# A change to a kernel

A Trainium2 kernel in raw Bass. Each change is traced through the code before it is run; then its result is given, and at the end why.

## The inputs

From the reference program:

~~~python
D_MODEL = 1024
BATCH = 1
SEQ = 512
DEPTH = 2
MIX_WIDTH = D_MODEL
CONV_WIDTH = MIX_WIDTH // 2
CONV_GROUPS = 8
CONV_K = 3
RET_HEADS = 4
RET_WIDTH = MIX_WIDTH - CONV_WIDTH
RET_HEAD_DIM = RET_WIDTH // RET_HEADS
CHUNK = 128
D_FF = 4 * D_MODEL
ROPE_BASE = 10000.0
EPS = 1e-6
N_MOD = 6
IN_SIZES = (CONV_WIDTH, CONV_WIDTH, CONV_WIDTH, RET_WIDTH, RET_WIDTH, RET_WIDTH, RET_WIDTH)
IN_COLS = sum(IN_SIZES)
IN_SPLITS = [int(s) for s in np.cumsum(IN_SIZES)[:-1]]
kernel_name = "hybrid_shortconv_retention_adaln_trunk"
_drawn_inputs = setup_inputs
def setup_inputs(seed: int = 0) -> dict:
    key = jax.random.key(seed)
    ks = jax.random.split(key, 14)
    f32 = jnp.float32
    x = jax.random.normal(ks[0], (BATCH, SEQ, D_MODEL), f32)
    c = jax.random.normal(ks[1], (BATCH, D_MODEL), f32)
    norm1_g = 1.0 + 0.05 * jax.random.normal(ks[2], (DEPTH, D_MODEL), f32)
    w_in = jax.random.normal(ks[3], (DEPTH, D_MODEL, IN_COLS), f32) * D_MODEL ** -0.5
    conv_w = jax.random.normal(ks[4], (DEPTH, CONV_K, CONV_WIDTH), f32) * CONV_K ** -0.5
    ret_norm_g = 1.0 + 0.05 * jax.random.normal(ks[5], (DEPTH, RET_WIDTH), f32)
    w_out = jax.random.normal(ks[6], (DEPTH, MIX_WIDTH, D_MODEL), f32) * MIX_WIDTH ** -0.5
    norm2_g = 1.0 + 0.05 * jax.random.normal(ks[7], (DEPTH, D_MODEL), f32)
    w_up = jax.random.normal(ks[8], (DEPTH, D_MODEL, D_FF), f32) * D_MODEL ** -0.5
    w_down = jax.random.normal(ks[9], (DEPTH, D_FF, D_MODEL), f32) * D_FF ** -0.5
    w_ada = jax.random.normal(ks[10], (DEPTH, D_MODEL, N_MOD * D_MODEL), f32) * (0.5 * D_MODEL ** -0.5)
    b_ada = 0.02 * jax.random.normal(ks[11], (DEPTH, N_MOD * D_MODEL), f32)
    final_g = 1.0 + 0.05 * jax.random.normal(ks[12], (D_MODEL,), f32)
    return {"x": x, "c": c, "norm1_g": norm1_g, "w_in": w_in, "conv_w": conv_w,
            "ret_norm_g": ret_norm_g, "w_out": w_out, "norm2_g": norm2_g,
            "w_up": w_up, "w_down": w_down, "w_ada": w_ada, "b_ada": b_ada,
            "final_g": final_g}
def setup_inputs(seed=0):
    import zlib
    import numpy as np
    out = dict(_drawn_inputs(seed))
    spreads = {}
    factors = {'ret_norm_g': 5.365}
    for name, (base, spread) in spreads.items():
        noise = np.random.default_rng([zlib.crc32(name.encode()), seed]).standard_normal(out[name].shape)
        drawn = base * np.exp(spread * noise) if base else spread * noise
        out[name] = __import__('jax').numpy.asarray(drawn.astype(out[name].dtype))
    for name, factor in factors.items():
        out[name] = (out[name] * factor).astype(out[name].dtype)
    return out
~~~

## The kernel

This version passes the check below. Parts that the changes do not touch are left out, as marked.

~~~python
from contextlib import ExitStack
import concourse.bass as bass
from concourse import mybir
P = 128
D = 1024
T = 512
DEPTH = 2
KT = D // P
HEADS = 4
EPS = 1e-6
SLOTS = 4
UNITS = 100
STEPS = UNITS // SLOTS
MODS = 6 * KT
# ... lines 15 to 20 stand in the diff
FIRST_MODS = 2 * KT
CHUNK = 4
CHUNKS = 4 * KT // CHUNK
PAIRS = 13
EARLY, ADAS = 12, MODS
# ... lines 26 to 28 left out
EA_QK, EA_HEAD, EA_UP, EA_PAIR = 0, 8, 16, 22
EA = EA_PAIR + 3 * PAIRS
ED_HEAD, ED_OUT, ED_DOWN = 0, 8, 20
ED_LAST = ED_DOWN + 7 * KT
ED = ED_LAST + 2 * KT
XS_H, XS_Y, XS_H2, XS_U = 0, 16, 24, 40
XS = 72
C_G1, C_G2, C_CONV, C_RET = 0, 8, 16, 28
PARAMS = 32
M_GATE1, M_SH2, M_SC2, M_GATE2 = range(2 * KT, MODS, KT)
# ... lines 39 to 43 left out
def trunk(nc, xT, c_cols, weights, ada, params, bias, final_g, identity, tables, outT):
    with ExitStack() as ctx:
        def sb(name, shape, dt=F32):
            return ctx.enter_context(nc.sbuf_tensor(name, shape, dt))
        def sem(name):
            return ctx.enter_context(nc.semaphore(name))
        arena_at = -(-nc.sbuf_base // 32) * 32
        arena = sb("arena", [P, 16, D])
        over = [arena_at]
        def view(name, shape, dt=F32):
            size = 4
            for n in shape[1:]:
                size *= n
            t = nc.alloc_sbuf_tensor_at(name, shape, dt, offset=over[0])
            over[0] += size
            assert over[0] <= arena_at + 16 * D * 4
            return t
        u_hi = view("u_hi", [P, 2 * CHUNK, T], F32R)
        u_lo = view("u_lo", [P, 2 * CHUNK, T], F32R)
        t_at = over[0]
        t_hi = view("t_hi", [P, 4, 4, T // 2], F32R)
# ... lines 65 to 70 stand in the diff
        over[0] = t_at + 4 * D * 4
        t_full = view("t_full", [P, 4, 4, T // 2])
        over[0] = arena_at
        y_hi = view("y_hi", [P, KT, T], F32R)
        qk_at = over[0]
        qkT = view("qkT", [P, 2 * HEADS, T])
        v_tok = view("v_tok", [P, HEADS, T])
        conv = view("conv", [P, T])[:]
        cc = view("cc", [P, T])[:]
        k_hi = view("k_hi", [P, T], F32R)
        k_lo = view("k_lo", [P, T], F32R)
        k_last = view("k_last", [P, P])
        vc_lo = view("vc_lo", [P, T], F32R)
        s_T_at = over[0]
        s_T = view("s_T", [P, 1280])
        over[0] = s_T_at
        sT_lo = view("sT_lo", [P, 1280], F32R)
        gr = view("gr", [P, T])
        egr = view("egr", [P, T])
        q_hi = view("q_hi", [P, T], F32R)
        q_lo = view("q_lo", [P, T], F32R)
        osq_hi, osq_lo = q_hi, q_lo
        over[0] = qk_at
# ... lines 94 to 112 left out
        ident = sb("ident", [P, P])
# ... lines 114 to 117 left out
        fin_g = sb("fin_g", [P, KT])
# ... lines 119 to 126 left out
        eps = sb("eps", [P, 1])
        vsum = sb("vsum", [P, HEADS])
        ones = sb("ones", [P, P])
        mean_d = sb("mean_d", [P, 1])
        mean_e = sb("mean_e", [P, P], F32R)
        buf_a = sb("buf_a", [P, 2, T])
        buf_b = sb("buf_b", [P, 2, T])
        ring = [buf_a[:, 0, :], buf_a[:, 1, :], buf_b[:, 0, :], buf_b[:, 1, :]]
        ssum = sb("ssum", [P, T])
        std = sb("std", [P, TOKEN_TILES])
        rstd = sb("rstd", [P, TOKEN_TILES])
        z = sb("z", [P, T + 2])
        ps = ctx.enter_context(nc.psum_tensor("ps", [P, 8, T], F32))
        S_BANK = (4, 5, 6, 6)
# ... lines 141 to 146 stand in the diff
        S1, S2, S3, S4 = range(4)
        T1, T2, T3, T4 = range(4)
        C11, M7, C12, C21 = range(4)
        rinv = ps[:, RMS, :]
        c_row = ps[:, 6:8, :].rearrange("p a t -> p (a t)")
        squared = [ps[:, i, :] for i in range(4)]
        xr = ps[:, STAT, :]
        c_in, par_in, fin_in, rope_in, decay_in = sem("c_in"), sem("par_in"), sem("fin_in"), sem("rope_in"), sem("decay_in")
# ... lines 155 to 170 left out
        evac_act = sem("evac_act")
        evac_dve = sem("evac_dve")
        xs_hi, xs_lo = sem("xs_hi"), sem("xs_lo")
        sq_ready = sem("sq_ready")
        ssum_added = sem("ssum_added")
# ... lines 176 to 181 stand in the diff
        c2_added = sem("c2_added")
        s_raw, s_hi_done, s_split = sem("s_raw"), sem("s_hi_done"), sem("s_split")
        t_raw, t_hi_done, t_split = sem("t_raw"), sem("t_hi_done"), sem("t_split")
        rope_step = sem("rope_step")
        rope_done = sem("rope_done")
# ... lines 187 to 197 left out
        out_ready, out_done = sem("out_ready"), sem("out_done")
# ... lines 199 to 205 left out
        def _(sp):
            def load_weight(l, step, j, free=True):
                u = l * UNITS + step * SLOTS + (SLOTS + j)
                if free:
                    sp.wait_ge(w_lo_done, u + 1)
                sp.dma_start(w_raw[:, j, :], weights[bass.ds(below(u, DEPTH * UNITS), 1), :, :].rearrange("a p n -> p (a n)")
                             ).then_inc(w_in[j], 16)
            def load_ada(b, slot, since):
                sp.wait_ge(ada_done, b + (SLOTS - since + 1))
# ... lines 215 to 222 left out
            sp.dma_start(c_col[:, 0, :], c_cols).then_inc(c_in, 16)
            sp.dma_start(ident[:], identity).then_inc(c_in, 16)
# ... lines 225 to 227 left out
            def load_shift(k):
                sp.dma_start(arena[:, 2 * k, :], ada[2 * k, :, :]).then_inc(sh_in[k], 16)
            def load_scale(k):
                sp.dma_start(arena[:, 2 * k + 1, :], ada[2 * k + 1, :, :]).then_inc(sc_in[k], 16)
            load_x(0)
            sp.dma_start(bia[:], bias).then_inc(par_in, 16)
            sp.dma_start(par[:], params).then_inc(par_in, 16)
# ... lines 235 to 237 left out
            for j in range(SLOTS):
                sp.dma_start(w_raw[:, j, :], weights[j, :, :]).then_inc(w_in[j], 16)
# ... lines 240 to 245 left out
            sp.dma_start(fin_g[:], final_g).then_inc(fin_in, 16)
            sp.wait_ge(w_lo_done, 2 * SLOTS)
            for l in range(DEPTH):
# ... lines 249 to 251 left out
                if l < 1:
                    at = slice(HEADS * T, HEADS * T + 2 * T)
                    sp.dma_start(tab[:, at], tables[:, at]).then_inc(rope_in, 16)
# ... lines 255 to 257 left out
                sp.dma_start(tab[:, at], tables[:, at]).then_inc(decay_in, 16)
# ... lines 259 to 262 left out
                for j in range(SLOTS):
                    load_weight(l, 7, j)
                    if j == 2:
                        sp.wait_ge(o_ps, l * HEADS + HEADS + 1)
# ... lines 267 to 276 left out
                with sp.Fori(0, 3) as i:
                    for q in range(4):
                        def rows():
                            if l < DEPTH - 1:
# ... lines 281 to 283 left out
                        if q < 2:
                            rows()
                        if q == 2:
                            with sp.If(i < 2):
                                rows()
# ... lines 289 to 300 stand in the diff
                out, hi, lo = ps[:, bank, at], hi[:, at], lo[:, at]
                wh, wl = high[:, j, k * P:(k + 1) * P], low[:, j, k * P:(k + 1) * P]
                nc.tensor.matmul(out, wh, hi, start=first, stop=False, skip_group_check=True)
                nc.tensor.matmul(out, wh, lo, start=False, stop=False, skip_group_check=True)
                return nc.tensor.matmul(out, wl, hi, start=False, stop=last, skip_group_check=True)
            def unit(u, j, bank, hi, lo, k0=0, first=True, last=True, high=w_hi, low=w_lo):
                pe.wait_ge(w_lo_done, u + (SLOTS + 1))
                for k in range(KT):
                    mm = three(bank, j, k, hi[:, k0 + k, :], lo[:, k0 + k, :], first and k == 0, last and k == KT - 1,
                               high=high, low=low)
                mm.then_inc(pe_unit, 1)
            def unit_half(j, bank, half, hi, lo, k0=0, first=True, last=True):
                for k in range(KT):
                    mm = three(bank, j, k, hi[:, k0 + k, :], lo[:, k0 + k, :], first and k == 0, last and k == KT - 1,
                               HALVES[half])
                if half:
                    mm.then_inc(pe_unit, 1)
                elif last:
                    mm.then_inc(pe_half, 1)
            def mean_squares(n, half, added, tiles=2):
                pe.wait_ge(ssum_added, added + 2)
                for t in range(half * 2, half * 2 + tiles):
                    mm = nc.tensor.matmul(ps[:, STAT, t:t + 1], ssum[:, t * P:(t + 1) * P], mean_d[:],
                                          start=True, stop=True, skip_group_check=True)
                mm.then_inc(stat_ps, 1)
            def spread(n, half, at):
                pe.wait_ge(norm_r, n * 4 + half * 2)
                nc.tensor.matmul(ps[:, RMS, at], ones[:], ssum[:, at], start=True, stop=True).then_inc(rinv_ps, 1)
# ... lines 329 to 337 left out
            def v_end(k0, tiles, xs=None):
                for units in ((0, 2), (2, 4)):
                    for k in range(k0, KT):
                        if xs is not None and units[0] == 0:
                            pe.wait_ge(xs_lo, xs + (k + 1))
                        for t in tiles:
                            mm = v_tile(k, t, units, False, k == KT - 1, own=xs is not None)
                            if k == KT - 1 and t < 3 and units[0]:
                                mm.then_inc(v_ready, 1)
                    mm.then_inc(pe_unit, 2)
            def v_step(u, xs, n, added):
                for units in ((0, 2), (2, 4)):
                    for j in range(*units):
                        pe.wait_ge(w_lo_done, u + (j + SLOTS + 1))
                    for part in ([0, 1],) if units[0] == 0 else ([0], [1]):
                        for k in range(KT):
                            if units[0] == 0:
                                pe.wait_ge(xs_lo, xs + (k + 1))
                            for t in part:
                                mm = v_tile(k, t, units, units[0] == 0 and k == 0, k == KT - 1, own=True)
                        if units[0]:
                            mm.then_inc(v_ready, 1)
# ... lines 360 to 370 left out
            def first_step(u, xs, n, added):
# ... lines 372 to 384 left out
                for j in (2, 3):
# ... lines 386 to 388 left out
                    if j == 2:
                        pe.wait_ge(xr_ready, n * 16)
                        spread(n, 1, HALVES[1])
# ... lines 392 to 395 left out
                for j in range(SLOTS):
                    for k in range(4, KT):
                        if j == 0:
                            pe.wait_ge(xs_lo, xs + (KT + k + 1))
                        mm = product(1, j, k)
                    mm.then_inc(pe_unit, 1)
            def down(u, u_split, evac, group):
                pe.wait_ge(xs_lo, u_split)
                for j in (2, 3):
                    pe.wait_ge(w_lo_done, u + (j + SLOTS + 1))
                    if j == 2:
                        pe.wait_ge(evac_dve, evac)
                    for m in range(2):
                        for k in range(CHUNK):
# ... lines 410 to 416 stand in the diff
                        pe.wait_ge(evac_dve, evac + (0 if m < 6 else m - 5))
                    if half:
# ... lines 419 to 425 stand in the diff
                        mm.then_inc(pe_half, 1)
            def pair(u, l, p, evac):
                def product(bank, w_high, w_low, high, low, first=False):
                    out = ps[:, bank, HALVES[0]]
                    for k in range(4):
                        wh, wl = w_high[:, k * P:(k + 1) * P], w_low[:, k * P:(k + 1) * P]
                        nc.tensor.matmul(out, wh, high(k), start=first and k == 0, stop=False, skip_group_check=True)
                        nc.tensor.matmul(out, wh, low(k), start=False, stop=False, skip_group_check=True)
                        mm = nc.tensor.matmul(out, wl, high(k), start=False, stop=k == 3, skip_group_check=True)
                    return mm
                def raw(bank, j, part, k0, half, first=False):
                    cols = slice(part * T, (part + 1) * T)
                    return product(bank, w_hi[:, j, cols], w_lo[:, j, cols], lambda k: h_hi[:, k0 + k, HALVES[half]],
                                   lambda k: h_lo[:, k0 + k, HALVES[half]], first)
                def mixed(bank, w_high, w_low, t, first=False):
                    return product(bank, w_high, w_low, lambda k: t_hi[:, t, k, :], lambda k: t_lo[:, t, k, :], first)
                pe.wait_ge(evac_act, evac)
# ... lines 443 to 458 left out
                product(C12, s_hi[:, S4, :], s_lo[:, S4, :], lambda k: h_hi[:, 4 + k, HALVES[1]],
                        lambda k: h_lo[:, 4 + k, HALVES[1]]).then_inc(pe_unit, 2)
# ... lines 461 to 479 left out
            for l in range(DEPTH):
                u0, ea, ed, xs = l * UNITS, l * EA, l * ED, l * XS
# ... lines 482 to 489 left out
                with pe.Fori(0, HEADS) as h:
# ... lines 491 to 496 left out
                    for jt in range(TOKEN_TILES - 1):
# ... lines 498 to 501 left out
                        for i, (k, q) in enumerate(((k_hi, q_hi), (k_hi, q_lo), (k_lo, q_hi))):
                            mm = nc.tensor.matmul(out, k[:, keys], q[:, queries], start=(i == 0), stop=(i == 2),
                                                  skip_group_check=True)
                        if jt != 2:
                            mm.then_inc(s_ps, 1)
                    nc.tensor.matmul(ps[:, S_BANK[3], S_COL[3]:S_COL[3] + P], k_last[:],
                                     qkT[:, bass.ds(h * 2, 1), 3 * P:T].rearrange("p a t -> p (a t)"),
                                     start=False, stop=True, skip_group_check=True).then_inc(s_ps, 1)
# ... lines 510 to 513 left out
                    for jt in range(TOKEN_TILES):
                        pe.wait_ge(sT_split, l * 16 + h * 4 + (jt + 1))
                        keys, decayed = slice(jt * P, (jt + 1) * P), slice(S_AT[jt], S_AT[jt] + T - jt * P)
                        for i, (v, w) in enumerate(((vc_hi, sT_hi), (vc_lo, sT_hi), (vc_hi, sT_lo))):
                            mm = nc.tensor.matmul(ps[:, O, jt * P:T], v[:, keys], w[:, decayed],
                                                  start=(jt == 0 and i == 0), stop=(jt == 3 and i == 2),
                                                  skip_group_check=True)
                    mm.then_inc(o_ps, 1)
                    pe.wait_ge(evac_dve, ed + h * 2 + 1)
# ... lines 523 to 525 left out
                    nc.tensor.matmul(ps[:, STAT, :], mean_e[:], osq_lo[:], start=False, stop=True).then_inc(var_ps, 1)
                    pe.wait_ge(evac_dve, ed + h * 2 + 2)
                    unit(uh + 3, 3, 3, h_hi, h_lo)
                for k0, k1 in ((0, 6), (6, KT)):
                    for j in range(SLOTS):
                        if k0 == 0:
                            pe.wait_ge(w_lo_done, u0 + (U_OUT + j + SLOTS + 1))
                        for k in range(k0, k1):
                            if j == 0:
                                pe.wait_ge(xs_lo, xs + (XS_Y + k + 1))
                            mm = three(j, j, k, y_hi[:, k, :], y_lo[:, k, :], k == 0, k == KT - 1)
                        if k0:
                            mm.then_inc(pe_unit, 1)
                n, added = l * 2 + 1, l * SQ
                for half in range(2):
                    for j in range(SLOTS):
                        if half == 0:
                            pe.wait_ge(w_lo_done, u0 + (U_OUT + SLOTS + j + SLOTS + 1))
                        if half or j >= 2:
                            pe.wait_ge(evac_dve, ed + (2 + ED_OUT + (j + 3 if half else j - 1)))
# ... lines 546 to 548 left out
                        if half and j == 1:
                            spread(n, 0, HALVES[0])
                first_step(u0 + U_UP, xs + XS_H2, n, added + SQ_MIX)
# ... lines 552 to 554 left out
                down(u0 + U_PLAIN, xs + (XS_U + CHUNK), ed + (2 + ED_DOWN), 0)
                pair(u0 + (U_PLAIN + 4), l, 0, ea + EA_PAIR)
                down(u0 + (U_PLAIN + 4), xs + (XS_U + CHUNK), ed + (2 + ED_DOWN + 4), 0)
                with pe.Fori(0, 3) as i:
                    for q in range(4):
                        u = u0 + i * 16 + (U_PAIR + 4 * q)
                        pair(u, l, i * 4 + (q + 1), ea + i * 12 + (EA_PAIR + 3 * q + 3))
                        down(u, xs + i * 8 + (XS_U + 8 + 4 * (q // 2)), ed + i * 16 + (2 + ED_DOWN + 8 + 4 * q),
                             1 - q // 2)
                n, added = l * 2 + 2, l * SQ + SQ_MIX
                pe.wait_ge(evac_act, ea + EA)
                pe.wait_ge(c2_added, l * (2 * PAIRS) + (2 * PAIRS + 4))
                pe.wait_ge(xs_lo, xs + (XS_U + 32))
                for half in range(2):
# ... lines 569 to 584 stand in the diff
                u = l * UNITS + step * SLOTS + (SLOTS + j)
                act.wait_ge(w_in[j], (l * STEPS + step) * 16 + 32)
                act.wait_ge(pe_unit, u + 1)
                nc.scalar.copy(w_hi[:, j, cols], w_raw[:, j, cols]).then_inc(w_hi_done, 1)
            def pe_has(l, u):
# ... lines 590 to 595 left out
            def norm_root(n, half, tiles=2):
                act.wait_ge(stat_ps, n * 2 + half)
                t = slice(half * 2, half * 2 + 2) if tiles == 2 else slice(0, tiles)
                nc.scalar.activation(std[:, t], ps[:, STAT, t], ACT.Sqrt, bias=eps[:, 0:1]).then_inc(norm_std, 1)
            def high(n, which, half, k):
                shift = 2 * k if which == 0 else M_SH2 + k
                act.wait_ge(xr_ready, n * 16 + (half * KT + k - 7))
                nc.scalar.activation(h_hi[:, k, HALVES[half]], (xr_all[:, k, :] if which else ring[k % 4])[:, HALVES[half]],
                                     ACT.Identity,
                                     bias=mod[:, shift:shift + 1]).then_inc(xs_hi, 1)
            def square(added, s, xk, at=WHOLE):
                act.wait_ge(ssum_added, added + s + 1)
                nc.scalar.activation(buf_a[:, s % 2, at], xk, ACT.Square).then_inc(sq_ready, 1)
            def between(l, step, n, which, squares):
                def tiles(*ks):
# ... lines 611 to 632 left out
            nc.scalar.activation(c_col[:, 1, :], c_col[:, 0, :], ACT.Exp, scale=-1.0).then_inc(c_exp, 1)
            act.wait_ge(consts, 1)
            nc.scalar.activation(warm[:], eps[:], ACT.Sqrt)
            nc.scalar.activation(mean_e[:], ones[:], ACT.Copy, scale=1.0 / P).then_inc(mean_ready, 1)
            for m in range(KT):
# ... lines 638 to 640 left out
                nc.scalar.activation(squared[m % 4] if m else ssum[:], x[:, m, :], ACT.Square).then_inc(x_squared, 1)
# ... lines 642 to 648 left out
            def first_shift(k):
# ... lines 650 to 653 left out
                nc.scalar.activation(mod[:, 2 * k:2 * k + 1], sh_sum[:, k:k + 1], ACT.Identity,
                                     bias=bia[:, 2 * k:2 * k + 1]).then_inc(sh_ready, 1)
# ... lines 656 to 664 left out
            act.wait_ge(norm_r, 1)
            for t in range(TOKEN_TILES):
                diag = nc.scalar.activation(ssum[:, t * P:(t + 1) * P], ident[:], ACT.Copy, scale=rstd[:, t:t + 1])
            diag.then_inc(norm_r, 1)
# ... lines 669 to 674 left out
            for l in range(DEPTH):
# ... lines 676 to 686 left out
                if l > 0:
                    act.wait_ge(evac_dve, l * ED + 2)
# ... lines 689 to 707 left out
                with act.Fori(0, HEADS) as h:
# ... lines 709 to 729 left out
                    nc.scalar.activation(buf_a[:, 1, :], ps[:, STAT, :], ACT.Sqrt, bias=eps[:, 0:1]).then_inc(std_ready, 1)
                    with act.If(h < HEADS - 1):
                        qk_high(l, below(h + 1, HEADS))
                    act.wait_ge(evac_dve, l * ED + h * 2 + (ED_HEAD + 4))
# ... lines 734 to 738 left out
                added = l * SQ
                for m in range(SLOTS):
                    split_hi(l, 7, m)
                    act.wait_ge(evac_dve, l * ED + (2 + ED_OUT + m + 1))
                    square(added, m, x[:, m, :])
                def out_square(half, j):
                    act.wait_ge(evac_dve, l * ED + (2 + ED_OUT + (half + 1) * SLOTS + j + 1))
# ... lines 746 to 749 left out
                def relu(tile, bank, j):
                    pe_has(l, j)
                    nc.scalar.activation(buf_a[:, tile % 2, :], ps[:, bank, :], ACT.Relu).then_inc(evac_act, 1)
                def u_square(tile, base, evac):
                    act.wait_ge(evac_act, l * EA + evac)
                    act.wait_ge(xs_lo, l * XS + base + (XS_U + tile - 1))
                    nc.scalar.activation(buf_b[:, tile % 2, :], buf_a[:, tile % 2, :], ACT.Square).then_inc(rsq_ready, 1)
# ... lines 757 to 780 left out
                def pair_step(i, q):
                    p, step = i * 4 + q, i * 4 + (10 + q)
                    evac = i * 12 + (EA_PAIR + 3 * q)
# ... lines 784 to 787 left out
                    nc.scalar.copy(ps[:, C12, HALVES[0]], ps[:, C11, HALVES[0]]).then_inc(pair_copied, 1)
                    pair_has(2)
                    nc.scalar.copy(buf_a[:, 1, HALVES[0]], ps[:, M7, HALVES[0]]).then_inc(pair_copied, 1)
                    pair_has(3)
                    nc.scalar.copy(ps[:, C21, HALVES[0]], ps[:, C12, HALVES[0]]).then_inc(pair_copied, 1)
                    pair_has(4)
                    nc.scalar.activation(buf_a[:, 0, HALVES[0]], ps[:, C11, HALVES[0]], ACT.Relu).then_inc(evac_act, 1)
                    pair_has(5)
                    nc.scalar.copy(buf_a[:, 1, HALVES[1]], ps[:, C12, HALVES[0]]).then_inc(pair_copied, 1)
# ... lines 797 to 811 left out
                    nc.scalar.activation(buf_a[:, 1, :], buf_a[:, 1, :], ACT.Relu).then_inc(evac_act, 1)
# ... lines 813 to 827 left out
                if l < DEPTH - 1:
# ... lines 829 to 831 left out
                        nc.scalar.copy(v_hi[:, j, :], w_raw[:, j, :]).then_inc(w_hi_done, 1)
                added = l * SQ + SQ_MIX
                def down_square(half, m):
                    act.wait_ge(evac_dve, l * ED + (2 + ED_LAST + half * KT + m + 1))
                    square(added, half * KT + m, x[:, m, HALVES[half]], HALVES[half])
# ... lines 837 to 852 stand in the diff
                dve.wait_ge(w_hi_done, l * UNITS + step * SLOTS + (SLOTS + j + 1))
                nc.vector.tensor_tensor(w_lo[:, j, cols], w_raw[:, j, cols], w_hi[:, j, cols].bitcast(F32), ALU.subtract
                                        ).then_inc(w_lo_done, 1)
            def pe_has(l, u):
                dve.wait_ge(pe_unit, l * UNITS + u + (SLOTS + 1))
            def reduce_ada(use, slot, j, pair, by=c_act[:]):
# ... lines 859 to 861 left out
                nc.vector.tensor_tensor_reduce(out=ada_raw[:, slot, :], in0=ada_raw[:, slot, :], in1=by,
                                               scale=1.0, scalar=0.0, op0=ALU.mult, op1=ALU.add,
                                               accum_out=ada_sum[:, j:j + 1]).then_inc(ada_done, 1)
            def add_bias(pair, col):
                dve.wait_ge(ada_done, pair * 2 + (SLOTS + 2))
                nc.vector.tensor_tensor(mod[:, bass.ds(col, 2)], ada_sum[:],
                                        bia[:, bass.ds(below(pair * 2 + FIRST_MODS, DEPTH * MODS, 2), 2)],
                                        ALU.add).then_inc(mod_added, 1)
# ... lines 870 to 886 left out
            def norm_scale(n, half, tiles=2):
                t0 = half * 2 if tiles == 2 else 0
                dve.wait_ge(norm_std, n * 2 + half)
                nc.vector.reciprocal(rstd[:, t0:t0 + tiles], std[:, t0:t0 + tiles]).then_inc(norm_r, 1)
                dve.wait_ge(norm_r, n * 4 + (half * 2 - 1))
                nc.vector.tensor_tensor(ssum[:, t0 * P:(t0 + tiles) * P].rearrange("p (a b) -> p a b", b=P),
# ... lines 893 to 898 stand in the diff
            def product(xs, n, which, half, k):
                if k == 0:
                    dve.wait_ge(gm_ready, n + (KT - 1) + 1)
                    dve.wait_ge(rinv_ps, n * 2 + half)
                if k >= 4 and which == 0:
                    dve.wait_ge(xs_lo, xs + (half * KT + k - 3))
                at = HALVES[half]
                xr_at = xr_all[:, k, at] if which else ring[k % 4][:, at]
                nc.vector.scalar_tensor_tensor(out=xr_at, in0=x[:, k, at], scalar=gm[:, which, k:k + 1],
                                               in1=rinv[:, at], op0=ALU.mult, op1=ALU.mult).then_inc(xr_ready, 1)
            def low(xs, which, half, k):
                shift = 2 * k if which == 0 else M_SH2 + k
                at = HALVES[half]
                dve.wait_ge(xs_hi, xs + (half * KT + k + 1))
                nc.vector.scalar_tensor_tensor(out=h_lo[:, k, at],
                                               in0=xr_all[:, k, at] if which else ring[k % 4][:, at],
                                               scalar=mod[:, shift:shift + 1], in1=h_hi[:, k, at].bitcast(F32),
                                               op0=ALU.add, op1=ALU.subtract).then_inc(xs_lo, 1)
            def between(l, step, xs, n, which, rest):
                def tiles(half, *ks):
# ... lines 919 to 924 left out
                norm_scale(n, 0)
                if which:
                    split_lo(l, step, 0)
                tiles(0, 0, 1)
                rest(1)
                tiles(0, 2, 3, 4)
                rest(2)
                tiles(0, 5, 6)
                rest(3)
                tiles(0, 7, 8)
                dve.wait_ge(w_lo_done, l * UNITS + (step * SLOTS + 2 * SLOTS + 2))
                split_lo(l, step, 2)
# ... lines 937 to 949 stand in the diff
                                        q_hi[:].bitcast(F32), ALU.subtract)
                nc.vector.tensor_tensor(k_lo[:], qkT[:, bass.ds(h * 2 + 1, 1), :].rearrange("p a t -> p (a t)"),
                                        k_hi[:].bitcast(F32), ALU.subtract).then_inc(qk_split, 1)
            def center_v(l, i, t):
# ... lines 954 to 959 left out
                nc.vector.tensor_reduce(vsum[:], vp, AX_X, ALU.add).then_inc(v_summed, 1)
                dve.wait_ge(v_summed, l * TOKEN_TILES + (i + 1))
                nc.vector.scalar_tensor_tensor(
                    out=v_tok[:, :, t * P:(t + 1) * P], in0=vsum[:].unsqueeze(2).to_broadcast([P, HEADS, P]),
                    scalar=-1.0 / P, in1=vp, op0=ALU.mult, op1=ALU.add).then_inc(v_centered, 1)
            def residual(m, bank, gate_col, at=WHOLE):
                xm = x[:, bass.ds(m, 1), at].rearrange("p a t -> p (a t)")
                nc.vector.scalar_tensor_tensor(out=xm, in0=ps[:, bank, at], scalar=mod[:, bass.ds(m + gate_col, 1)],
                                               in1=xm, op0=ALU.mult, op1=ALU.add).then_inc(evac_dve, 1)
            dve.sem_inc(w_lo_done, SLOTS)
            dve.sem_inc(ada_done, SLOTS)
            dve.sem_inc(evac_dve, 2)
# ... lines 972 to 978 left out
            nc.vector.memset(ones[:], 1.0).then_inc(consts, 1)
            dve.wait_ge(c_exp, 1)
            nc.vector.tensor_scalar(c_col[:, 1, :], c_col[:, 1, :], 1.0, None, ALU.add).then_inc(c_step, 1)
            dve.wait_ge(c_step, 1)
            nc.vector.reciprocal(c_col[:, 1, :], c_col[:, 1, :]).then_inc(c_step, 1)
            dve.wait_ge(c_step, 2)
            nc.vector.tensor_tensor(c_col[:, 1, :], c_col[:, 0, :], c_col[:, 1, :], ALU.mult).then_inc(c_step, 1)
# ... lines 986 to 992 left out
            for m in range(1, KT):
                if m == 4:
                    dve.wait_ge(par_in, 32)
                    nc.vector.tensor_scalar(sc_bias[:], bia[:, 1:2 * KT:2], 1.0, None, ALU.add).then_inc(sc_summed, 1)
# ... lines 997 to 1002 left out
            def first_scale(k):
                dve.wait_ge(sc_in[k], 16)
                nc.vector.tensor_tensor_reduce(out=arena[:, 2 * k + 1, :], in0=arena[:, 2 * k + 1, :], in1=c_row,
                                               scale=1.0, scalar=0.0, op0=ALU.mult, op1=ALU.add,
                                               accum_out=sc_sum[:, k:k + 1]).then_inc(sc_summed, 1)
            def first_gain(k):
                dve.wait_ge(sc_summed, k + 2)
                nc.vector.tensor_scalar(gm[:, 0, k:k + 1], sc_sum[:, k:k + 1], sc_bias[:, k:k + 1],
                                        par[:, C_G1 + k:C_G1 + k + 1], ALU.add, ALU.mult).then_inc(gm_ready, 1)
            def first_product(k):
                if k == 0:
                    dve.wait_ge(rinv_ps, 1)
# ... lines 1015 to 1017 left out
                nc.vector.scalar_tensor_tensor(out=xr, in0=x[:, k, :], scalar=gm[:, 0, k:k + 1],
                                               in1=rinv, op0=ALU.mult, op1=ALU.mult).then_inc(xr_ready, 1)
# ... lines 1020 to 1031 left out
            nc.vector.tensor_tensor_reduce(out=arena[:, 0, :], in0=arena[:, 0, :], in1=c_row,
                                           scale=1.0, scalar=0.0, op0=ALU.mult, op1=ALU.add,
                                           accum_out=sh_sum[:, 0:1]).then_inc(sh_summed, 1)
            dve.wait_ge(norm_std, 1)
            nc.vector.reciprocal(rstd[:], std[:]).then_inc(norm_r, 1)
            dve.wait_ge(sh_summed, 1)
            nc.vector.tensor_scalar(mod[:, 0:1], sh_sum[:, 0:1], bia[:, 0:1], None, ALU.add).then_inc(sh_ready, 1)
# ... lines 1039 to 1049 left out
            for l in range(DEPTH):
# ... lines 1051 to 1163 left out
                def t_first():
# ... lines 1165 to 1169 left out
                    for k in range(4):
                        mm = nc.vector.scalar_tensor_tensor(out=t_of(T3, k), in0=xr_all[:, 4 + k, HALVES[1]],
# ... lines 1172 to 1174 left out
                def t_second():
                    for t, of, half, seen in ((T2, T1, 1, 2), (T4, T2, 0, 4)):
                        dve.wait_ge(t_raw, l * 5 + seen)
                        for k in range(4):
                            mm = nc.vector.scalar_tensor_tensor(out=t_of(t, k), in0=xr_all[:, 4 + k, HALVES[half]],
# ... lines 1180 to 1247 left out
                def pair_step(i, q):
# ... lines 1249 to 1286 left out
                    nc.vector.tensor_tensor(buf_a[:, 1, HALVES[0]], buf_a[:, 1, HALVES[0]], ps[:, C21, HALVES[0]],
                                            ALU.add).then_inc(c2_added, 1)
                    nc.vector.tensor_tensor(buf_a[:, 1, HALVES[1]], buf_a[:, 1, HALVES[1]], ps[:, M7, HALVES[0]],
                                            ALU.add).then_inc(c2_added, 1)
# ... lines 1291 to 1299 left out
                    split_lo(l, step + 1, 1, slice(T, D) if q < 4 else slice(0, D))
# ... lines 1301 to 1311 left out
                if l < DEPTH - 1:
                    dve.wait_ge(mod_added, l * 24 + 32)
                    norm_gain(l * 2 + 2, 0, mod[:, 1:2 * KT:2],
                              par[:, bass.ds(below(l * PARAMS + PARAMS + C_G1, DEPTH * PARAMS, KT), KT)])
                residuals(U_LAST - 4, 1)
                split_lo(l, 23, 3)
                if l < DEPTH - 1:
                    for j in range(2):
# ... lines 1320 to 1346 stand in the diff
                pool.wait_ge(rinv_ps, n * 2 - 1)
                zero = z[:, 0:1].to_broadcast([P, T])
                nc.gpsimd.tensor_tensor(ssum[:], zero, zero, ALU.add).then_inc(ssum_clear, 1)
            def add_square(n, added, s, slot, at=WHOLE):
                pool.wait_ge(sq_ready, added + s + 1)
                pool.wait_ge(ssum_clear, n)
                pool.wait_ge(ssum_added, added + s + 2)
                nc.gpsimd.tensor_tensor(ssum[:, at], ssum[:, at], buf_a[:, slot, at], ALU.add).then_inc(ssum_added, 1)
# ... lines 1355 to 1358 left out
            pool.sem_inc(ssum_added, 2)
# ... lines 1360 to 1375 left out
            for l in range(DEPTH):
                def current(h, n, roped):
                    pool.wait_ge(rope_done, l * 8 + roped)
                    pool.wait_ge(o_ps, n + 1)
                    nc.gpsimd.tensor_tensor(k_last[:], qkT[:, bass.ds(h * 2 + 1, 1), 3 * P:T].rearrange("p a t -> p (a t)"),
                                            z[:, 0:1].to_broadcast([P, P]), ALU.add).then_inc(cur_ready, 1)
                for j in range(2 * SLOTS):
                    a, b = buf_a[:, j % 2, :], buf_b[:, j % 2, :]
                    pool.wait_ge(evac_act, l * EA + (EA_QK + j + 1))
                    nc.gpsimd.tensor_tensor(a, a, cos, ALU.mult)
                    nc.gpsimd.tensor_tensor(b, b, sin, ALU.mult).then_inc(rope_step, 1)
                    pool.wait_ge(rope_step, l * 8 + (j + 1))
                    nc.gpsimd.tensor_tensor(qkT[:, j, :], a, b, ALU.add).then_inc(rope_done, 1)
# ... lines 1389 to 1392 left out
                clear_sum(l * 2 + 1)
                for s in range(SQ_MIX):
                    if s == 8:
                        pool.wait_ge(w_lo_done, l * UNITS + (8 * SLOTS + 2 * SLOTS + 1))
                        split_lo(l, 8, 1)
# ... lines 1398 to 1405 stand in the diff
    off = np.arange(T)[None, :] - np.arange(P)[:, None]
    for h in range(HEADS):
        log_g = np.log1p(-np.exp2(-5.0 - h))
        decay[h] = np.where(off >= 0, np.exp(log_g * np.maximum(off, 0)), 0.0) * P ** -0.5
    half = P // 2
# ... lines 1411 to 1420 left out
def weight_stream(w_in, w_out, w_up, w_down):
    import numpy as np
    units = []
    for l in range(DEPTH):
# ... lines 1425 to 1445 left out
def kernel(x, c, norm1_g, w_in, conv_w, ret_norm_g, w_out, norm2_g, w_up, w_down, w_ada, b_ada, final_g):
# ... lines 1447 to 1471 left out
    outT = nc.dram_tensor("outT", (KT, P, T), F32, kind="ExternalOutput").ap()
# ... lines 1473 to 1475 left out
~~~

## The check

Each version is built for the chip and then run in the instruction-level simulator with its race detector on. The run must end, and the outputs must be finite and agree with the reference within bounds. A version can fail by a data race, a semaphore race, a deadlock, NaN or inf, wrong values, a read of memory that it has not written, or a refusal by the build. The simulator fills memory that was never written with NaN and refuses most reads of bytes that still belong to an earlier tile.

## Change 1, to the kernel above

~~~diff
--- before.py
+++ after.py
@@ -15,6 +15,8 @@
 TOKEN_TILES = T // P
 HALVES = (slice(0, T // 2), slice(T // 2, T))
 WHOLE = slice(0, T)
+PARTS = (slice(0, 3 * P), slice(3 * P, T))
+PART_TILES = ((0, 1, 2), (3,))
 HALVES_D = (slice(0, D // 2), slice(D // 2, D))
 SQ_MIX, SQ_MLP = 4 + 2 * 4, 2 * KT
 SQ = SQ_MIX + SQ_MLP
@@ -65,6 +67,8 @@
         t_lo = view("t_lo", [P, 4, 4, T // 2], F32R)
         over[0] = t_at
         xr_all = view("xr_all", [P, KT, T])
+        over[0] = t_at
+        x_gained = view("x_gained", [P, KT, T])
         over[0] = t_at + 2 * D * 4
         v_hi = view("v_hi", [P, 2, D], F32R)
         v_lo = view("v_lo", [P, 2, D], F32R)
@@ -141,6 +145,7 @@
         S_COL = (0, 0, 0, 256)
         S_AT = (0, 512, 896, 1152)
         STAT, RMS, O = 4, 5, 7
+        LAST_RMS = 0
         OUT_BANK = ((6, 7, 0, 1), (2, 3, 6, 7))
         QK_BANK = (4, 5, 2, 3)
         LAST_BANK = ((0, 1, 2, 3, 6, 7, 0, 1), (2, 3, 6, 7, 2, 3, 6, 7))
@@ -176,6 +181,7 @@
         ssum_clear = sem("ssum_clear")
         stat_ps, norm_std, norm_r, rinv_ps = sem("stat_ps"), sem("norm_std"), sem("norm_r"), sem("rinv_ps")
         gm_ready = sem("gm_ready")
+        xg_ready = sem("xg_ready")
         xr_ready = sem("xr_ready")
         pair_ps = sem("pair_ps")
         pair_copied = sem("pair_copied")
@@ -289,12 +295,12 @@
                 load_step(l, 23, 0, 0)
                 if l < DEPTH - 1:
                     load_step(l, 24, 0, 0)
-            for half, at in enumerate(HALVES):
-                for k in range(0, KT, 2):
-                    sp.wait_ge(out_ready, half * KT + k + 2)
-                    sp.dma_start(outT[k:k + 2, :, at].rearrange("k p t -> p k t"), x[:, k:k + 2, at]
-                                 ).then_inc(out_done, 16)
-            sp.wait_ge(out_done, 16 * KT)
+            for part, tiles in ((0, 2), (1, 4)):
+                for k in range(0, KT, tiles):
+                    sp.wait_ge(out_ready, part * 4 + k // tiles + 1)
+                    sp.dma_start(outT[k:k + tiles, :, PARTS[part]].rearrange("k p t -> p k t"),
+                                 x[:, k:k + tiles, PARTS[part]]).then_inc(out_done, 16)
+            sp.wait_ge(out_done, 16 * 6)
         @block.tensor
         def _(pe):
             def three(bank, j, k, hi, lo, first, last, at=WHOLE, high=w_hi, low=w_lo):
@@ -410,7 +416,17 @@
                             mm = three(2 * j + m, j, CHUNK * m + k, u_hi[:, CHUNK * group + k, :],
                                        u_lo[:, CHUNK * group + k, :], k == 0, k == CHUNK - 1)
                     mm.then_inc(pe_unit, 1)
-            def down_half(j, half, evac):
+            def last_mean(n, part, added):
+                pe.wait_ge(ssum_added, added + 2)
+                for t in PART_TILES[part]:
+                    nc.tensor.matmul(ps[:, STAT, t:t + 1], ssum[:, t * P:(t + 1) * P], mean_d[:],
+                                     start=t == PART_TILES[part][0], stop=False, skip_group_check=True)
+                pe.wait_ge(sq_ready, DEPTH * SQ - KT + part * KT)
+                for t in PART_TILES[part]:
+                    mm = nc.tensor.matmul(ps[:, STAT, t:t + 1], buf_a[:, 1, t * P:(t + 1) * P], mean_d[:],
+                                          start=False, stop=True, skip_group_check=True)
+                mm.then_inc(stat_ps, 1)
+            def down_half(j, half, evac, at):
                 for m in (2 * j, 2 * j + 1):
                     bank = LAST_BANK[half][m]
                     if half == 0 and m >= 4:
@@ -419,7 +435,7 @@
                         pe.wait_ge(evac_dve, evac + (m + 3 if m < 4 else m + 5))
                     for k in range(CHUNK):
                         mm = three(bank, j, CHUNK * (m % 2) + k, u_hi[:, CHUNK + k, :], u_lo[:, CHUNK + k, :],
-                                   k == 0, k == CHUNK - 1, HALVES[half])
+                                   k == 0, k == CHUNK - 1, at)
                     if half and m % 2:
                         mm.then_inc(pe_unit, 1)
                     else:
@@ -569,16 +585,23 @@
                     for j in range(SLOTS):
                         if half == 0:
                             pe.wait_ge(w_lo_done, u0 + (U_LAST + j + SLOTS + 1))
-                        down_half(j, half, ed + (2 + ED_LAST))
-                        if half and j == 0:
-                            mean_squares(n, 0, added + KT)
-                        if half and j == 1:
-                            spread(n, 0, HALVES[0])
+                        if l < DEPTH - 1:
+                            down_half(j, half, ed + (2 + ED_LAST), HALVES[half])
+                            if half and j == 0:
+                                mean_squares(n, 0, added + KT)
+                            if half and j == 1:
+                                spread(n, 0, HALVES[0])
+                        else:
+                            down_half(j, half, ed + (2 + ED_LAST), PARTS[half])
+                            if half and j == 0:
+                                last_mean(n, 0, added + KT - 1)
+                            if half and j == 1:
+                                spread(n, 0, PARTS[0])
                 if l < DEPTH - 1:
                     v_step(u0 + UNITS, xs + XS, n, added + SQ_MLP)
-            mean_squares(2 * DEPTH, 1, DEPTH * SQ)
-            pe.wait_ge(out_ready, KT)
-            spread(2 * DEPTH, 1, HALVES[1])
+            last_mean(2 * DEPTH, 1, DEPTH * SQ - 2)
+            pe.wait_ge(norm_r, DEPTH * 8 + 2)
+            nc.tensor.matmul(ps[:, LAST_RMS, PARTS[1]], ones[:], ssum[:, PARTS[1]], start=True, stop=True).then_inc(rinv_ps, 1)
         @block.scalar
         def _(act):
             def split_hi(l, step, j, cols=slice(0, D)):
@@ -837,16 +860,33 @@
                 def down_squares(j):
                     down_square(1, 2 * j)
                     down_square(1, 2 * j + 1)
-                for m in range(KT):
-                    down_square(0, m)
+                def last_square(part, m):
+                    at = PARTS[part]
+                    act.wait_ge(evac_dve, l * ED + (2 + ED_LAST + part * KT + m + 1))
+                    if m > 1:
+                        act.wait_ge(ssum_added, added + part * (KT - 1) + m + 1)
+                    nc.scalar.activation(buf_a[:, m % 2, at], x[:, m, at], ACT.Square).then_inc(sq_ready, 1)
+                    nc.scalar.activation(x_gained[:, m, at], x[:, m, at], ACT.Copy, scale=fin_g[:, m:m + 1]
+                                         ).then_inc(xg_ready, 1)
+                def last_root(part):
+                    act.wait_ge(stat_ps, DEPTH * 4 + part)
+                    t = slice(PART_TILES[part][0], PART_TILES[part][-1] + 1)
+                    nc.scalar.activation(std[:, t], ps[:, STAT, t], ACT.Sqrt, bias=eps[:, 0:1]).then_inc(norm_std, 1)
                 if l < DEPTH - 1:
+                    for m in range(KT):
+                        down_square(0, m)
                     between(l, 24, l * 2 + 2, 0, down_squares)
-                if l > DEPTH - 2:
-                    down_squares(0)
-                    norm_root(l * 2 + 2, 0)
-                    for j in range(1, SLOTS):
-                        down_squares(j)
-                    norm_root(l * 2 + 2, 1)
+                else:
+                    act.wait_ge(fin_in, 16)
+                    act.wait_ge(ssum_added, added + 2)
+                    for m in range(KT):
+                        last_square(0, m)
+                    last_square(1, 0)
+                    last_square(1, 1)
+                    last_root(0)
+                    for m in range(2, KT):
+                        last_square(1, m)
+                    last_root(1)
         @block.vector
         def _(dve):
             def split_lo(l, step, j, cols=slice(0, D)):
@@ -893,6 +933,16 @@
                                         ident[:].unsqueeze(1).to_broadcast([P, tiles, P]),
                                         rstd[:, t0:t0 + tiles].unsqueeze(2).to_broadcast([P, tiles, P]), ALU.mult
                                         ).then_inc(norm_r, 1)
+            def last_scale(part):
+                t = slice(PART_TILES[part][0], PART_TILES[part][-1] + 1)
+                tiles = len(PART_TILES[part])
+                dve.wait_ge(norm_std, DEPTH * 4 + part)
+                nc.vector.reciprocal(rstd[:, t], std[:, t]).then_inc(norm_r, 1)
+                dve.wait_ge(norm_r, DEPTH * 8 + (part * 2 - 1))
+                nc.vector.tensor_tensor(ssum[:, PARTS[part]].rearrange("p (a b) -> p a b", b=P),
+                                        ident[:].unsqueeze(1).to_broadcast([P, tiles, P]),
+                                        rstd[:, t].unsqueeze(2).to_broadcast([P, tiles, P]), ALU.mult
+                                        ).then_inc(norm_r, 1)
             def norm_gain(n, which, scale, g):
                 nc.vector.scalar_tensor_tensor(out=gm[:, which, :], in0=scale, scalar=1.0, in1=g,
                                                op0=ALU.add, op1=ALU.mult).then_inc(gm_ready, 1)
@@ -937,13 +987,14 @@
                 split_lo(l, step, 3)
                 norm_scale(n, 1)
                 tiles(1, *range(KT + 1))
-            def final(half):
-                at = HALVES[half]
-                dve.wait_ge(fin_in, 16)
-                dve.wait_ge(rinv_ps, 4 * DEPTH + half)
-                for k in range(KT):
-                    nc.vector.scalar_tensor_tensor(out=x[:, k, at], in0=x[:, k, at], scalar=fin_g[:, k:k + 1],
-                                                   in1=rinv[:, at], op0=ALU.mult, op1=ALU.mult).then_inc(out_ready, 1)
+            def final(part, k0, k1):
+                at = PARTS[part]
+                dve.wait_ge(xg_ready, part * KT + k1)
+                dve.wait_ge(rinv_ps, 4 * DEPTH + part)
+                nc.vector.tensor_tensor(x[:, k0:k1, at], x_gained[:, k0:k1, at],
+                                        ps[:, LAST_RMS if part else RMS, at].unsqueeze(1)
+                                        .to_broadcast([P, k1 - k0, at.stop - at.start]),
+                                        ALU.mult).then_inc(out_ready, 1)
             def qk_low(l, h):
                 dve.wait_ge(qk_hi_done, l * HEADS + h + 1)
                 nc.vector.tensor_tensor(q_lo[:], qkT[:, bass.ds(h * 2, 1), :].rearrange("p a t -> p (a t)"),
@@ -1320,27 +1371,32 @@
                         dve.wait_ge(w_hi_done, l * UNITS + (25 * SLOTS + j + 1))
                         nc.vector.tensor_tensor(v_lo[:, j, :], w_raw[:, j, :], v_hi[:, j, :].bitcast(F32), ALU.subtract
                                                 ).then_inc(w_lo_done, 1)
-                def down_rest(j):
+                def down_rest(j, at=HALVES[1]):
                     for m in (2 * j, 2 * j + 1):
                         if m % 2:
                             pe_has(l, U_LAST + j)
                         else:
                             dve.wait_ge(pe_half, l * 16 + (SLOTS + KT + j + 1))
-                        residual(m, LAST_BANK[1][m], M_GATE2, HALVES[1])
+                        residual(m, LAST_BANK[1][m], M_GATE2, at)
+                halves = HALVES if l < DEPTH - 1 else PARTS
                 for m in range(KT):
                     dve.wait_ge(pe_half, l * 16 + (SLOTS + m + 1))
-                    residual(m, LAST_BANK[0][m], M_GATE2, HALVES[0])
+                    residual(m, LAST_BANK[0][m], M_GATE2, halves[0])
                 if l < DEPTH - 1:
                     between(l, 24, l * XS + XS, l * 2 + 2, 0, down_rest)
-                if l > DEPTH - 2:
-                    down_rest(0)
-                    norm_scale(l * 2 + 2, 0)
-                    down_rest(1)
-                    final(0)
-                    down_rest(2)
-                    down_rest(3)
-                    norm_scale(l * 2 + 2, 1)
-                    final(1)
+                else:
+                    down_rest(0, PARTS[1])
+                    last_scale(0)
+                    down_rest(1, PARTS[1])
+                    final(0, 0, 2)
+                    down_rest(2, PARTS[1])
+                    final(0, 2, 4)
+                    down_rest(3, PARTS[1])
+                    final(0, 4, 6)
+                    last_scale(1)
+                    final(0, 6, 8)
+                    final(1, 0, 4)
+                    final(1, 4, 8)
         @block.gpsimd
         def _(pool):
             def clear_sum(n):
@@ -1398,8 +1454,17 @@
                     add_square(l * 2 + 1, l * SQ, s, s % 2, WHOLE if s < SLOTS else HALVES[s // SLOTS - 1])
                 clear_sum(l * 2 + 2)
                 added = l * SQ + SQ_MIX
-                for s in range(SQ_MLP):
-                    add_square(l * 2 + 2, added, s, s % 2, HALVES[s // KT])
+                if l < DEPTH - 1:
+                    for s in range(SQ_MLP):
+                        add_square(l * 2 + 2, added, s, s % 2, HALVES[s // KT])
+                else:
+                    pool.wait_ge(ssum_clear, l * 2 + 2)
+                    for part, at in enumerate(PARTS):
+                        for m in range(KT - 1):
+                            pool.wait_ge(sq_ready, added + part * KT + m + 1)
+                            pool.wait_ge(ssum_added, added + part * (KT - 1) + m + 2)
+                            nc.gpsimd.tensor_tensor(ssum[:, at], ssum[:, at], buf_a[:, m % 2, at], ALU.add
+                                                    ).then_inc(ssum_added, 1)
 def shape_tables():
     import numpy as np
     decay = np.zeros((HEADS, P, T), np.float64)
~~~

### Trace

1. Hunks in order.
 - `PARTS` = columns 0:384 and 384:512. `PART_TILES` = (0,1,2) and (3,).
 - `x_gained` is a view at `t_at`; `LAST_RMS` is PSUM bank 0; `xg_ready` is a new semaphore.
 - SP stores outT in 4 + 2 DMAs, on `out_ready` and `out_done`.
 - PE gets `last_mean` (bank 4, `ssum`, `buf_a`), an `at` argument for `down_half`, and a final spread into bank 0; the wait on `out_ready` goes.
 - ACT gets `last_square` (`buf_a`, `x_gained`) and `last_root`.
 - DVE gets `last_scale` and `final(part, k0, k1)`, and a column argument for `down_rest`.
 - Pool adds 7 squares per part instead of 8 in the last layer.

2. Does `x_gained` hit live bytes? `u_hi` and `u_lo` take 8*512*4 = 16 KiB each, so `t_at` is arena+32 KiB. `x_gained` takes 32..48 KiB, exactly `xr_all`, inside the 64 KiB arena. The live `u_hi`/`u_lo` that `down_half` reads lie below it. `t_hi` shares the bytes, and PE reads it in `pair`. The first ACT write follows `act.wait_ge(evac_dve, ... ED_LAST + 1)`, whose residual waited for `pe_half` from `down_half`. That comes after every `pair` in PE order, and the Trainium skill's tensor engine page states that matmuls complete in program order. DVE uses of `xr_all` in `t_first` and `t_second` also precede that residual. `v_hi` is used here only for l < DEPTH-1. `over[0]` is reset on the next line, so later views do not move.

3. Pool counts, l=1: `added` = 28+12 = 40. `ssum_added` starts at 2, so it stands at 42; `sq_ready` stands at 40. Part 0 waits for `ssum_added` 42 (m=0), 45 (m=3), 48 (m=6), leaving 49. Part 1 m=0 waits for 49, m=6 for 55, leaving 56. The `sq_ready` waits are 41..47 and 49..55; the skipped values 48 and 56 are the m=7 squares. The clear is awaited by `ssum_clear` 4, and `clear_sum(4)` waits for `rinv_ps` 7, which norms 0 to 3 give (1+2+2+2).

4. Does PE read complete sums? `last_mean(n, 0, 47)` waits for `ssum_added` 49 and `sq_ready` 56-8 = 48. Part 1 passes 54, so it waits for 56, then `sq_ready` 56. Both match step 3, and the m=7 square is in `buf_a[:, 1]`, the slot read. Eight squares enter the mean.

5. Does the start flag spoil the accumulation? Part 0 has start=True only at t=0, which clears the bits of bank 4. Columns 1 and 2 then find clear bits and overwrite; the second loop finds set bits and adds. This is the idiom of `first_mm` only on the first matmul in a bank, with disjoint columns, that the skill's PSUM page gives. Part 1 starts at t=3 and clears the bits, not the data, of columns 0..2, whose groups are finished. Bank 4 is not in `LAST_BANK`. ACT's read in `last_root(0)` precedes part 1 through `norm_std`, `norm_r` 16 and the PE spread. No partial sum is lost.

6. Reuse of `buf_a`. Part 0 m=0,1 follow `ssum_added` 42. m=2 waits for 43 (add 0 done), m=7 for 48 (six adds, m=5 done). Part 1 m=0 and m=1 wait for no add; could they overwrite squares in use? They write columns 384:512, while part 0's Pool and PE readers take 0:384. m=2 waits for 40+7+3 = 50, eight adds, so part 1 m=0 has been read; m=7 waits for 55, thirteen adds, so m=5 has. Slot 1 after m=7 is not rewritten.

7. Norm counters. Before norm 4, `stat_ps`, `norm_std` and `rinv_ps` are 7 and `norm_r` is 14. `last_root` waits for 8 and 9; `last_scale` waits for 8 and 9. The reciprocal raises `norm_r` to 15, then the wait 16-1 = 15, and the product gives 16; part 1 gives 17, waits for 17, gives 18. The spread waits for 16, the tail for 18. `final` waits for `rinv_ps` 8 and 9.

8. `ssum` writes by `last_scale(0)` cover 0:384, while Pool may be adding at 384:512: disjoint. PE's reads of 0:384 are ordered through `stat_ps` and `norm_std`. With one tile in part 1, the rearrange and both broadcasts are [P,1,128], and `std[:, 3:4]` is the column ACT wrote.

9. Down banks with new widths. Half 0 uses banks 0,1,2,3,6,7,0,1; m=6 waits for evac+1, when bank 0 has been read. Half 1 m=0 into bank 2 waits for evac+3 (m=2 read), m=2 into bank 6 for evac+5 (m=4 read), m=4 into bank 2 again for evac+9, m=7 into bank 7 for evac+12 (half 1 m=3 read). Widths 384 and 128 both fit one bank. `pe_half` and `pe_unit` counts are unchanged.

10. What guarded the removed `out_ready` wait? It kept the second spread off bank 5 while DVE read it. The second spread now writes bank 0, last read by the half 0 m=6 residual, earlier on DVE than the products giving `norm_r` 18; half 1 never uses bank 0. DVE may read bank 5 meanwhile: another bank.

11. Deadlock? PE: down 0, `last_mean(0)`, down 1, spread, down 2, down 3, `last_mean(1)`. DVE: rest 0, `last_scale(0)`, rest 1, `final(0,0,2)`, rest 2, and so on. ACT: part 0 squares, part 1 m=0,1 (need rest 0, hence down 0 only), `last_root(0)`, the rest. Down 1 needs only half 0 residuals. Spread needs `last_scale(0)`, which precedes rest 1. Down 2 needs rest 0, down 3 needs evac+11 and +12, from rest 1. `last_scale(1)` needs ACT m=7 and so rest 3, which precedes it. No cycle.

12. `final` and x. `xg_ready` is raised after each m's square and copy, so k1, or 8+k1, covers every ACT read of the x tiles overwritten. Residuals of part 1 touch other columns than the part 0 products and stores. Operands: `x_gained` in SBUF, one PSUM input, shapes [P,2,384] or [P,4,128]. ACT now reads `fin_g` after `fin_in` 16, with the same Copy and column scale form as `diag`. The value is x times gain times rinv.

13. Stores: `out_ready` waits are 1,2,3,4 then 5,6, matching the DVE order of six products. Six DMAs give 96 = 16*6. Together they cover all 8 tiles and both parts.

14. Layer 0 keeps `HALVES`, `mean_squares`, `between` and the Pool loop; `down_rest` defaults to `HALVES[1]`.

15. No fault found. The riskiest new access is the unguarded part 1 write of `buf_a` beside part 0 readers, closed by `at = PARTS[part]`. Next is `x_gained` over `t_hi`, closed by the `evac_dve` wait. The omitted lines include the remaining users of the arena and of `buf_a` before the last phase. The forecast is a pass.

Verdict before the run: it passes the check (chance of passing: 88 in 100).

### Result

The version passed the check. It also gave the right result on a Trainium2 chip.

## Why change 1 passed

A near version failed with a data race:

~~~text
PsumBankConflict: PSUM bank conflict (core 0): PE WRITE(ps) and the earlier DVE READ(ps) both use PSUM bank 5, partitions 0-31, and nothing orders them: the earlier instruction is DVE instruction #1303 and engine PE is only synchronized with DVE instructions through #1302.
Prior Instruction I-9832 : DVE TensorTensor wait:S[rinv_ps]>=8 out=[dt.float32@x_set+3072:[[4096, 128], [512, 2], [1, 384]]] in=[dt.float32@x_gained_54_set+3072:[[4096, 128], [512, 2], [1, 384]], dt.float32@ps_set+2560:[[4096, 128], [0, 2], [1, 384]]] op=AluOpType.mult  update:S[out_ready]++1
[cut]
~~~

From that version to this one:

~~~diff
--- before.py
+++ after.py
@@ -146,4 +146,5 @@
         S_AT = (0, 512, 896, 1152)
         STAT, RMS, O = 4, 5, 7
+        LAST_RMS = 0
         OUT_BANK = ((6, 7, 0, 1), (2, 3, 6, 7))
         QK_BANK = (4, 5, 2, 3)
@@ -420,5 +421,5 @@
                 for t in PART_TILES[part]:
                     nc.tensor.matmul(ps[:, STAT, t:t + 1], ssum[:, t * P:(t + 1) * P], mean_d[:],
-                                     start=True, stop=False, skip_group_check=True)
+                                     start=t == PART_TILES[part][0], stop=False, skip_group_check=True)
                 pe.wait_ge(sq_ready, DEPTH * SQ - KT + part * KT)
                 for t in PART_TILES[part]:
@@ -600,6 +601,6 @@
                     v_step(u0 + UNITS, xs + XS, n, added + SQ_MLP)
             last_mean(2 * DEPTH, 1, DEPTH * SQ - 2)
-            pe.wait_ge(out_ready, 3)
-            spread(2 * DEPTH, 1, PARTS[1])
+            pe.wait_ge(norm_r, DEPTH * 8 + 2)
+            nc.tensor.matmul(ps[:, LAST_RMS, PARTS[1]], ones[:], ssum[:, PARTS[1]], start=True, stop=True).then_inc(rinv_ps, 1)
         @block.scalar
         def _(act):
@@ -992,5 +993,6 @@
                 dve.wait_ge(rinv_ps, 4 * DEPTH + part)
                 nc.vector.tensor_tensor(x[:, k0:k1, at], x_gained[:, k0:k1, at],
-                                        rinv[:, at].unsqueeze(1).to_broadcast([P, k1 - k0, at.stop - at.start]),
+                                        ps[:, LAST_RMS if part else RMS, at].unsqueeze(1)
+                                        .to_broadcast([P, k1 - k0, at.stop - at.start]),
                                         ALU.mult).then_inc(out_ready, 1)
             def qk_low(l, h):
~~~

The riskiest place is the second spread. PE issues it once `last_scale(1)` has filled `ssum`, but DVE's next instruction, `final(0, 6, 8)`, still reads the first spread in bank 5.

In the near version PE waited for `out_ready` 3, which covers three of the four part 0 products, and then wrote bank 5. The message names the fourth: DVE #1303, with output at `x_set+3072` (tile 6) and input at `ps_set+2560` (bank 5). PE was ordered only through #1302, likely the `ssum` product of `last_scale(1)`. Disjoint columns do not help: the message and the skill's PSUM page both count a conflict by bank and 32-partition quadrant.

`LAST_RMS = 0` moves the write to bank 0, whose last DVE reader is the half 0 residual of m=6. `pe.wait_ge(norm_r, DEPTH * 8 + 2)` (18) comes after that residual in DVE order. `LAST_RMS if part else RMS` makes the part 1 products read bank 0.

By the PSUM page's rule on written bits, the near version's `start=True` for every t would also have made the second loop overwrite columns 0 and 1, leaving only the m=7 square. That fault alone was not run. `start=t == PART_TILES[part][0]` keeps all eight squares.

The trace in hindsight. The forecast was right. Step 10 decided it: it asked what the removed `out_ready` wait guarded and closed the question with bank 0 and `norm_r` 18. Step 5 closed the start flag, the other difference from the near version. Step 15 ranked `buf_a` and `x_gained` as the riskiest accesses, whereas the near run broke at step 10's bank. Steps 2 and 15 rest partly on left-out users of the arena and of `buf_a`; the simulator pass settles those for the simulator, and the chip run gave the right result.

To carry over. When a change splits the readers of a PSUM bank into several instructions or moves one behind the next producer, check that the next matmul into that bank waits for the last reader, even at disjoint columns, or writes a bank whose last reader its wait already covers.
